# Final output stage: where the second gate's rows, post-norm weights and output tiles sit in SBUF, when they are loaded, and which semaphores count the output stores

A Trainium2 kernel in raw Bass, reviewed for correctness before it was run.

## The reference

~~~python
import math
import jax, jax.numpy as jnp
from jax import lax
import numpy as np
D_MODEL = 2048
BATCH = 1
SEQ = 256
DEPTH = 1
DEC_BATCH = 1
DEC_SEQ = 256
PAST_LEN = 128
RET_HEADS = 8
RET_DK = 128
RET_DV = 128
RET_QK = RET_HEADS * RET_DK
RET_WIDTH = RET_HEADS * RET_DV
CHUNK = 128
DIFF_HEADS = 8
DIFF_DQK = 64
DIFF_DV = 128
DIFF_QK = DIFF_HEADS * 2 * DIFF_DQK
DIFF_WIDTH = DIFF_HEADS * DIFF_DV
Q_BLOCK = 128
MIX_WIDTH = RET_WIDTH + DIFF_WIDTH
P_IN = 2 * RET_QK + 2 * RET_WIDTH + 2 * DIFF_QK + DIFF_WIDTH
PEER_HEADS = 8
PEER_NKEYS = 128
PEER_N = PEER_NKEYS * PEER_NKEYS
PEER_QDIM = 256
PEER_TOPK = 16
TOKEN_BLOCK = 128
EPS = 1e-6
kernel_name = "hybrid_retention_diffattn_peer_encoder"
def _rmsnorm(x, w):
    xf = x.astype(jnp.float32)
    y = xf * lax.rsqrt(jnp.mean(xf * xf, axis=-1, keepdims=True) + EPS)
    return (y * w.astype(jnp.float32)).astype(x.dtype)
def _modulate(h, shift, scale):
    return h * (1 + scale[:, None, :]) + shift[:, None, :]
def _retention_direction(q, k, v, log_gamma, strict):
    b, nh, t, dk = q.shape
    dv = v.shape[-1]
    nc = t // CHUNK
    dt = q.dtype
    qc = q.reshape(b, nh, nc, CHUNK, dk)
    kc = k.reshape(b, nh, nc, CHUNK, dk)
    vc = v.reshape(b, nh, nc, CHUNK, dv)
    lg = log_gamma.astype(jnp.float32)[:, None]
    pos = jnp.arange(CHUNK, dtype=jnp.float32)
    rel = pos[:, None] - pos[None, :]
    mask = (rel > 0) if strict else (rel >= 0)
    intra_decay = jnp.where(mask[None], jnp.exp(lg[:, :, None] * jnp.maximum(rel, 0.0)[None]), 0.0).astype(dt)
    scores = jnp.einsum("bhncd,bhnsd->bhncs", qc, kc) * intra_decay[None, :, None]
    intra = jnp.einsum("bhncs,bhnsv->bhncv", scores, vc)
    k_decay = jnp.exp(lg * (CHUNK - pos)[None]).astype(dt)
    chunk_kv = jnp.einsum("bhnsd,hs,bhnsv->nbhdv", kc, k_decay, vc)
    chunk_decay = jnp.exp(lg[:, 0] * CHUNK).astype(dt)[None, :, None, None]
    def step(state, kv_c):
        return state * chunk_decay + kv_c, state
    _, prev = lax.scan(step, jnp.zeros((b, nh, dk, dv), dt), chunk_kv)
    q_decay = jnp.exp(lg * pos[None]).astype(dt)
    cross = jnp.einsum("bhncd,hc,nbhdv->bhncv", qc, q_decay, prev)
    return (intra + cross).reshape(b, nh, t, dv)
def _hybrid_mixer(h, w_in, w_out, ret_decay_fwd, ret_decay_bwd, ret_gn_w,
                  lam_q1, lam_k1, lam_q2, lam_k2, diff_subln_w, layer_idx):
    b, t, _ = h.shape
    f32 = jnp.float32
    proj = h @ w_in
    sizes = (RET_QK, RET_QK, RET_WIDTH, RET_WIDTH, DIFF_QK, DIFF_QK, DIFF_WIDTH)
    points = [int(p) for p in np.cumsum(sizes)[:-1]]
    rq, rk, rv, rg, dq, dk, dv = jnp.split(proj, points, axis=-1)
    def heads(z, nh, d):
        return z.reshape(b, t, nh, d).transpose(0, 2, 1, 3)
    q = heads(rq, RET_HEADS, RET_DK)
    k = heads(rk, RET_HEADS, RET_DK) * (RET_DK ** -0.5)
    v = heads(rv, RET_HEADS, RET_DV)
    lg_f = jax.nn.log_sigmoid(ret_decay_fwd.astype(f32))
    lg_b = jax.nn.log_sigmoid(ret_decay_bwd.astype(f32))
    o_f = _retention_direction(q, k, v, lg_f, False)
    o_b = jnp.flip(_retention_direction(jnp.flip(q, 2), jnp.flip(k, 2), jnp.flip(v, 2), lg_b, True), 2)
    o = (o_f + o_b).astype(f32)
    mu = jnp.mean(o, axis=-1, keepdims=True)
    var = jnp.mean(jnp.square(o - mu), axis=-1, keepdims=True)
    o = (o - mu) * lax.rsqrt(var + EPS)
    o = o.transpose(0, 2, 1, 3).reshape(b, t, RET_WIDTH) * ret_gn_w.astype(f32)
    ret_out = (jax.nn.silu(rg.astype(f32)) * o).astype(h.dtype)
    lam_init = 0.8 - 0.6 * math.exp(-0.3 * layer_idx)
    lam = (jnp.exp(jnp.sum(lam_q1.astype(f32) * lam_k1.astype(f32)))
           - jnp.exp(jnp.sum(lam_q2.astype(f32) * lam_k2.astype(f32))) + lam_init)
    qd = dq.reshape(b, t, DIFF_HEADS, 2, DIFF_DQK).transpose(0, 2, 3, 1, 4)
    kd = dk.reshape(b, t, DIFF_HEADS, 2, DIFF_DQK).transpose(0, 2, 3, 1, 4)
    vd = heads(dv, DIFF_HEADS, DIFF_DV)
    nq = t // Q_BLOCK
    qb = jnp.moveaxis(qd.reshape(b, DIFF_HEADS, 2, nq, Q_BLOCK, DIFF_DQK), 3, 0)
    slopes = 2.0 ** (-8.0 * jnp.arange(1, DIFF_HEADS + 1, dtype=f32) / DIFF_HEADS)
    kpos = jnp.arange(t, dtype=f32)
    def attend(args):
        qi, start = args
        s = jnp.einsum("bhmqd,bhmkd->bhmqk", qi, kd).astype(f32) * (DIFF_DQK ** -0.5)
        qpos = start.astype(f32) + jnp.arange(Q_BLOCK, dtype=f32)
        dist = jnp.abs(qpos[:, None] - kpos[None, :])
        s = s - slopes[None, :, None, None, None] * dist[None, None, None]
        p = jax.nn.softmax(s, axis=-1)
        a = p[:, :, 0] - lam * p[:, :, 1]
        return jnp.einsum("bhqk,bhkv->bhqv", a.astype(vd.dtype), vd)
    od = lax.map(attend, (qb, jnp.arange(nq, dtype=jnp.int32) * Q_BLOCK))
    od = jnp.moveaxis(od, 0, 2).reshape(b, DIFF_HEADS, t, DIFF_DV).astype(f32)
    od = od * lax.rsqrt(jnp.mean(od * od, axis=-1, keepdims=True) + EPS) * diff_subln_w.astype(f32) * (1.0 - lam_init)
    diff_out = od.transpose(0, 2, 1, 3).reshape(b, t, DIFF_WIDTH).astype(h.dtype)
    return jnp.concatenate([ret_out, diff_out], axis=-1) @ w_out
def _peer(h, w_query, sub_keys, u_tab, v_tab):
    b, t, d = h.shape
    xf = h.reshape(b * t // TOKEN_BLOCK, TOKEN_BLOCK, d)
    def block(xb):
        q = (xb @ w_query).reshape(TOKEN_BLOCK, PEER_HEADS, 2, PEER_QDIM // 2)
        s = jnp.einsum("nhpd,hpkd->nhpk", q, sub_keys).astype(jnp.float32)
        sv, si = lax.top_k(s, PEER_TOPK)
        cand = sv[:, :, 0, :, None] + sv[:, :, 1, None, :]
        cidx = si[:, :, 0, :, None] * PEER_NKEYS + si[:, :, 1, None, :]
        cand = cand.reshape(TOKEN_BLOCK, PEER_HEADS, PEER_TOPK * PEER_TOPK)
        cidx = cidx.reshape(TOKEN_BLOCK, PEER_HEADS, PEER_TOPK * PEER_TOPK)
        top_s, top_pos = lax.top_k(cand, PEER_TOPK)
        eidx = jnp.take_along_axis(cidx, top_pos, axis=-1).reshape(TOKEN_BLOCK, PEER_HEADS * PEER_TOPK)
        g = jax.nn.softmax(top_s, axis=-1).reshape(TOKEN_BLOCK, PEER_HEADS * PEER_TOPK)
        u = u_tab[eidx]
        hid = jax.nn.gelu(jnp.einsum("nd,ned->ne", xb, u), approximate=False)
        w = (g * hid.astype(jnp.float32)).astype(xb.dtype)
        return jnp.einsum("ne,ned->nd", w, v_tab[eidx])
    return lax.map(block, xf).reshape(b, t, d)
def _layer(x, c, l, ada_w, ada_b, mix_pre_w, mix_post_w, ffn_pre_w, ffn_post_w,
           w_in, w_out, ret_decay_fwd, ret_decay_bwd, ret_gn_w,
           diff_lambda_q1, diff_lambda_k1, diff_lambda_q2, diff_lambda_k2, diff_subln_w,
           peer_w_query, peer_sub_keys, peer_u, peer_v):
    mod = jax.nn.silu(c) @ ada_w[l] + ada_b[l]
    sh1, sc1, g1, sh2, sc2, g2 = jnp.split(mod, 6, axis=-1)
    h = _modulate(_rmsnorm(x, mix_pre_w[l]), sh1, sc1)
    o = _hybrid_mixer(h, w_in[l], w_out[l], ret_decay_fwd[l], ret_decay_bwd[l], ret_gn_w[l],
                      diff_lambda_q1[l], diff_lambda_k1[l], diff_lambda_q2[l], diff_lambda_k2[l],
                      diff_subln_w[l], l)
    x = x + g1[:, None, :] * _rmsnorm(o, mix_post_w[l])
    h = _modulate(_rmsnorm(x, ffn_pre_w[l]), sh2, sc2)
    o = _peer(h, peer_w_query[l], peer_sub_keys[l], peer_u[l], peer_v[l])
    return x + g2[:, None, :] * _rmsnorm(o, ffn_post_w[l])
def setup_inputs(seed: int = 0) -> dict:
    key = jax.random.key(seed)
    ks = jax.random.split(key, 32)
    f32 = jnp.float32
    nrm = lambda k, shape, s: jax.random.normal(k, shape, f32) * s
    base_logit = jnp.log(2.0 ** (5.0 + jnp.arange(RET_HEADS, dtype=f32)) - 1.0)
    return {
        "x_prompt": nrm(ks[0], (BATCH, SEQ, D_MODEL), 1.0),
        "x_sample": nrm(ks[1], (DEC_BATCH, DEC_SEQ, D_MODEL), 1.0),
        "c_prompt": nrm(ks[2], (BATCH, D_MODEL), 1.0),
        "c_sample": nrm(ks[3], (DEC_BATCH, D_MODEL), 1.0),
        "ada_w": nrm(ks[4], (DEPTH, D_MODEL, 6 * D_MODEL), 0.5 * D_MODEL ** -0.5),
        "ada_b": nrm(ks[5], (DEPTH, 6 * D_MODEL), 0.02),
        "mix_pre_w": 1.0 + nrm(ks[6], (DEPTH, D_MODEL), 0.02),
        "mix_post_w": 1.0 + nrm(ks[7], (DEPTH, D_MODEL), 0.02),
        "ffn_pre_w": 1.0 + nrm(ks[8], (DEPTH, D_MODEL), 0.02),
        "ffn_post_w": 1.0 + nrm(ks[9], (DEPTH, D_MODEL), 0.02),
        "w_in": nrm(ks[10], (DEPTH, D_MODEL, P_IN), D_MODEL ** -0.5),
        "w_out": nrm(ks[11], (DEPTH, MIX_WIDTH, D_MODEL), MIX_WIDTH ** -0.5),
        "ret_decay_fwd": base_logit[None] + nrm(ks[12], (DEPTH, RET_HEADS), 0.1),
        "ret_decay_bwd": base_logit[None] + nrm(ks[13], (DEPTH, RET_HEADS), 0.1),
        "ret_gn_w": 1.0 + nrm(ks[14], (DEPTH, RET_WIDTH), 0.02),
        "diff_lambda_q1": nrm(ks[15], (DEPTH, DIFF_DQK), 0.1),
        "diff_lambda_k1": nrm(ks[16], (DEPTH, DIFF_DQK), 0.1),
        "diff_lambda_q2": nrm(ks[17], (DEPTH, DIFF_DQK), 0.1),
        "diff_lambda_k2": nrm(ks[18], (DEPTH, DIFF_DQK), 0.1),
        "diff_subln_w": 1.0 + nrm(ks[19], (DEPTH, DIFF_DV), 0.02),
        "peer_w_query": nrm(ks[20], (DEPTH, D_MODEL, PEER_HEADS * PEER_QDIM), D_MODEL ** -0.5),
        "peer_sub_keys": nrm(ks[21], (DEPTH, PEER_HEADS, 2, PEER_NKEYS, PEER_QDIM // 2), (PEER_QDIM // 2) ** -0.5),
        "peer_u": nrm(ks[22], (DEPTH, PEER_N, D_MODEL), D_MODEL ** -0.5),
        "peer_v": nrm(ks[23], (DEPTH, PEER_N, D_MODEL), D_MODEL ** -0.5),
    }
def reference(x_prompt, x_sample, c_prompt, c_sample, ada_w, ada_b, mix_pre_w, mix_post_w,
              ffn_pre_w, ffn_post_w, w_in, w_out, ret_decay_fwd, ret_decay_bwd, ret_gn_w,
              diff_lambda_q1, diff_lambda_k1, diff_lambda_q2, diff_lambda_k2, diff_subln_w,
              peer_w_query, peer_sub_keys, peer_u, peer_v):
    def run(x, c):
        for l in range(DEPTH):
            x = _layer(x, c, l, ada_w, ada_b, mix_pre_w, mix_post_w, ffn_pre_w, ffn_post_w,
                       w_in, w_out, ret_decay_fwd, ret_decay_bwd, ret_gn_w,
                       diff_lambda_q1, diff_lambda_k1, diff_lambda_q2, diff_lambda_k2, diff_subln_w,
                       peer_w_query, peer_sub_keys, peer_u, peer_v)
        return x
    y_prompt = run(x_prompt, c_prompt)
    y_sample = run(x_sample, c_sample)
    return (y_prompt, y_sample)
_drawn_inputs = setup_inputs
def setup_inputs(seed=0):
    import zlib
    import numpy as np
    out = dict(_drawn_inputs(seed))
    spreads = {}
    factors = {'ffn_post_w': 8.0, 'ret_gn_w': 2.908}
    for name, (base, spread) in spreads.items():
        noise = np.random.default_rng([zlib.crc32(name.encode()), seed]).standard_normal(out[name].shape)
        drawn = base * np.exp(spread * noise) if base else spread * noise
        out[name] = __import__('jax').numpy.asarray(drawn.astype(out[name].dtype))
    for name, factor in factors.items():
        out[name] = (out[name] * factor).astype(out[name].dtype)
    return out
~~~

## The kernel before

This version passed the check below.

Parts that the change does not touch are left out, as marked.

~~~python
import math
import numpy as np
P = 128
D = 2048
KD = D // P
SEQ = 256
GROUPS = 2
TPG = SEQ // P
NT = GROUPS * TPG
T = NT * P
HEADS = 8
DQK = 64
MODS = 6
NB = 512
ADA_BLOCKS = 2 * D // NB
LATE = (MODS - 2) * KD
PIECE = D // 2
PIECES = 2 * LATE // 8
WT = KD * P
WV = KD // 4 * 3 * P
EPS = 1e-6
LAM_INIT = 0.8 - 0.6 * math.exp(-0.3 * 0)
PEER_HEADS = 8
NKEYS = 128
TOPK = 16
SLOTS = PEER_HEADS * TOPK
WOC = 256
RSQRT_MAGIC = 0x5F3759DF
LOWEST = -3.0e38
GATHERED = 1
DT = NT - GATHERED
ND = DT * P
RING = 4
HALF = D // 2
PAIRS = NKEYS // 2
def build_program(nc, x, ct, c_rows, ada_w, ada_wt, ada_b, rows, w_t, w_v, w_o, w_q, keys_t, decay, lams, post1, pre2, post2,
                  u_t, u_tab, v_tab, ident_c, dist_c, alibi_c, iota_c, out, mod_d, silu_d, mix_d, g_d, w_d):
    import concourse.bass as bass
    from concourse import mybir
    from contextlib import ExitStack
    f32, i32, u32, f32r = mybir.dt.float32, mybir.dt.int32, mybir.dt.uint32, mybir.dt.float32r
    ALU, ACT, AX = mybir.AluOpType, mybir.ActivationFunctionType, mybir.AxisListType.X
    ds = bass.ds
    with ExitStack() as ctx:
        def sbuf(name, shape, dtype=f32):
            return ctx.enter_context(nc.sbuf_tensor("sb_" + name, shape, dtype))
        def semaphore(name):
            return ctx.enter_context(nc.semaphore(name))
# ... lines 49 to 52 left out
        big_x, big_h, big_m, big_w = (arena[:, a:a + n] for a, n in zip((X0, H0, M0, W0), sizes))
        small = sbuf("small", [P, 11264])
        def placed(name, at, shape, dtype=f32):
            return nc.alloc_sbuf_tensor_at("sb_" + name, shape, dtype, offset=base + 4 * at)
# ... lines 57 to 70 left out
        def carver(arena):
# ... lines 72 to 76 left out
            return take
        take = carver(small)
        k_t, q_t, dk_t, dq_t = (take(T) for _ in range(4))
        vd = take(NT * 2 * P).rearrange("p (t m c) -> p t m c", t=NT, m=2)
# ... lines 81 to 84 left out
        decay_tab = take(384)
        ret_p = take(GROUPS * 512).rearrange("p (g s t) -> p g s t", g=GROUPS, s=TPG)
        soft = take(4 * 512).rearrange("p (u m k) -> p u m k", u=4, m=2)
        attn = take(4 * SEQ).rearrange("p (u k) -> p u k", u=4)
        attn_t = take(4 * SEQ).rearrange("p (u s q) -> p u s q", u=4, s=TPG)
        alibi = take(2 * SEQ).rearrange("p (t k) -> p t k", t=TPG)
        take = carver(small)
        keys_sb = take(2 * PEER_HEADS * NKEYS)
        qt_sb = take(2 * T).rearrange("p (m t) -> p m t", m=2)
# ... lines 94 to 96 left out
        slot_keys = take(2 * NT * SLOTS).rearrange("p (m t s) -> p m t s", m=2, t=NT)
        eidx = small[:, 8192:8704].bitcast(u32).rearrange("p (t s) -> p t s", t=NT)
        gates = small[:, 8704:9216].rearrange("p (t s) -> p t s", t=NT)
        mod_rows = small[0:GROUPS, 0:2 * NB].rearrange("g (r n) -> g r n", r=2)
        cols_in = small[:, 6 * NB + 256:6 * NB + 384]
        lam_in = small[:, 6 * NB:6 * NB + 4 * DQK].rearrange("p (v d) -> p v d", v=4)
        bias_rows = small[0:GROUPS, 3 * NB:5 * NB].rearrange("g (r n) -> g r n", r=2)
        ada_ring = [big_w[:, 0:8192], big_h]
        silu_r, silu_re = (small[0:GROUPS * KD, a:a + P] for a in (4096, 4096 + P))
        silu_b = big_x[:, 0:GROUPS * D].rearrange("p (g d) -> p g d", g=GROUPS)
        col_ring = big_x[:, GROUPS * D:GROUPS * D + 4 * PIECE].rearrange("p (r d) -> p r d", r=4)
        ada_ring = [a.rearrange("p (k n) -> p k n", k=KD) for a in ada_ring]
        mix_hi = rounded("mix_hi", X0, [P, KD, T])
        mix_lo = rounded("mix_lo", M0, [P, KD, T])
        post1_sb, pre2_sb = (small[:, i * D:(i + 1) * D] for i in (1, 2))
        coefs = [[big_w[:, i * D:(i + 1) * D] for i in (4, 5, 6)], [small[:, 3 * D:4 * D], small[:, 4 * D:5 * D], big_w[:, 0:D]]]
        wq_ring = [big_w[:, 4096:8192], big_w[:, 8192:12288]]
        wq_ring = [w.rearrange("p (k n) -> p k n", k=KD) for w in wq_ring]
        h2_t = placed("h2_t", M0, [P, KD, T])
        gather_ring = small[:, 0:RING * D].rearrange("p (r d) -> p r d", r=RING)
        by_slot = small[:, 0:3 * ND].rearrange("p (v n) -> p v n", v=3)
        hot = small[:, 2048:6144].rearrange("p (r v x k) -> p r v x k", r=4, v=2, x=4)
        table_sb = arena[:, H0 + D:H0 + D + NKEYS * P].rearrange("p (i n) -> p i n", i=NKEYS)
        at = H0 + D
        raw_ring = placed("raw_ring", at, [P, 2, D])
        at += 2 * D
        g_ring = arena[:, at:at + 2 * ND].rearrange("p (r n) -> p r n", r=2)
        gelu_sb = arena[:, at + 2 * ND:at + 4 * ND].rearrange("p (r n) -> p r n", r=2)
        w_ring = arena[:, at + 4 * ND:at + 6 * ND].rearrange("p (r n) -> p r n", r=2)
        at += 6 * ND
        raw_hi = rounded("raw_hi", at, [P, 2, D])
        raw_lo = rounded("raw_lo", at + 2 * D, [P, 2, D])
        at = W0 + D
        h2_hi = rounded("h2_hi", at, [P, KD, ND])
        h2_lo = rounded("h2_lo", at + KD * ND, [P, KD, ND])
        wraw_ring = placed("wraw_ring", at, [P, 2, 2, ND])
        w_hi = rounded("w_hi", at + 4 * ND, [P, 2, 2, ND])
        w_lo = rounded("w_lo", at + 8 * ND, [P, 2, 2, ND])
        y_dense = arena[:, at + 12 * ND:at + 12 * ND + DT * D].rearrange("p (t d) -> p t d", t=DT)
        acc = big_h[:, 0:D]
        gate2_sb, post2_sb, out_sb, out2_sb = (small[:, i * D:(i + 1) * D] for i in range(4))
        take = carver(tiny)
        ss_x = take(8)
        rstd_x = take(8)
        nt_a, nt_b, nt_y = take(8), take(8), take(8)
        silu_c = take(2 * KD)
        silu_e = take(2 * KD)
        lg_all = take(2 * HEADS)
        lg_t = [take(2 * HEADS) for _ in range(3)]
        lg_h = take(2)
        lam_dot = take(4)
        lam = take(2)
        bn6 = take(NT * 6).rearrange("p (t s) -> p t s", t=NT)
        mv = take(NT * 2).rearrange("p (t s) -> p t s", t=NT)
        nmax = take(4 * 2).rearrange("p (u m) -> p u m", u=4)
        esum = take(4 * 2).rearrange("p (u m) -> p u m", u=4)
        coef = take(4 * 2).rearrange("p (u m) -> p u m", u=4)
        iota = sbuf("iota", [P, NKEYS])
        iota16 = iota[:, 0:TOPK]
        stage = [take(RING).bitcast(u32) for _ in range(2)]
        hid = take(RING)
        ss_out = take(4)
        dif_ss = take(4)
        sub_w = take(1)
        hid_all = take(SLOTS)
        mod_cols = hid_all.rearrange("p (g c) -> p g c", g=GROUPS)
        mod_part = take(4 * 8).rearrange("p (s g c) -> p s g c", s=2, g=GROUPS)
        ret_out = sbuf("ret_out", [P, 8 * P])
        h_tmp = ret_out[:, :].rearrange("p (r t) -> p r t", r=2)
        take = carver(ret_out)
        ret_o = take(NT * P).rearrange("p (t c) -> p t c", t=NT)
        diff_o = take(NT * P).rearrange("p (t c) -> p t c", t=NT)
        tops = sbuf("tops", [P, PIECE])
        products = tops[:, :]
        mod_bias, mod_late = tops[:, 0:P], tops[:, P:2 * P]
        take = carver(tops)
        top_v = take(2 * NT * TOPK).rearrange("p (m t k) -> p m t k", m=2, t=NT)
        top_i = take(2 * NT * TOPK).bitcast(u32).rearrange("p (m t k) -> p m t k", m=2, t=NT)
        top_if = take(2 * NT * TOPK).rearrange("p (m t k) -> p m t k", m=2, t=NT)
        best_v = take(NT * TOPK).rearrange("p (t k) -> p t k", t=NT)
        best_p = take(NT * TOPK).bitcast(u32).rearrange("p (t k) -> p t k", t=NT)
        part_u = take(NT * TOPK).bitcast(u32)
        part_f = take(NT * TOPK)
        pick = take(2 * NT * TOPK).rearrange("p (m t k) -> p m t k", m=2, t=NT)
        soft_e = take(NT * TOPK)
        pair_id = take(NT * TOPK).rearrange("p (t k) -> p t k", t=NT)
        psum = ctx.enter_context(nc.psum_tensor("ps_all", [P, 8 * NB], f32))
        def bank(i):
            return psum[:, i * NB:(i + 1) * NB]
        names = """consts rows_in x_in cols_in sumsq silu_e silu colsT cols_ev a1_cols lg_e lam_e lg_rdy
            silu_rows silu_out silu_in col_in0 col_in1 col_in2 col_in3 col_a col_used late_cols late_t late_row late_out bias_in
            ada_in0 ada_in1 ada_mm ada_row mod_out0 mod_out1 xs xtr h_tmp h_high h_low
            w_in0 w_in1 w_high w_low mix_out mix_in alibi_in proj proj_ev gate
            dlog dtab ret_s ret_pd ret_v ret_n dif_s dif_sd dif_m dif_e dif_c dif_t dif_te dif_v dif_sq dif_n out_t out_te
            mix_hi mix_lo wo_half wo_mm wo_act wo_dve coef_in gate1_in shift2_in coef o_sq x1 x1_sq h2 grp_done h2tr h2tr_ev
            wq_in0 wq_in1 key_in q_mm q_ev sc_mm sc_dve gl_in gl_exp eidx_rdy
            h2_hi h2_lo g_fin bs_t bs_ev g_ones g_hot g_mm g_ev g_out g_quarter0 g_quarter1 g_quarter2 g_quarter3 ru_in0 ru_in1 rg_in0 rg_in1 raw_hi raw_lo up_mm gelu w_rdy w_out0 w_out1
            h2_ps stage gr_in0 gr_in1 gr_in2 gr_in3 gr_used hid_rdy hid_gelu slot_w
            rv_in0 rv_in1 rw_in0 rw_in1 whi wlo down_mm down_ev acc_sq y y_out fin_in
            dve act spare""".split()
        S = {n: semaphore("s_" + n) for n in names}
        block = ctx.enter_context(nc.Block())
        def wait(eng, name, value):
            if not isinstance(value, int) or value > 0:
                eng.wait_ge(S[name], value)
        def wait_alone(eng, name, value):
            wait(eng, name, value)
            eng.sem_inc(S["spare"], 1)
        PRE1, GN, SUB = 4 * KD, 5 * KD, 5 * KD + HEADS
        MOD_ROWS = 2 * 2 * KD
        def groups_of(unit):
            return unit // TPG, unit % TPG
        @block.sync
        def _(sp):
            sp.dma_start(silu_c, ct).then_inc(S["consts"], 16)
            sp.dma_start(silu_r, c_rows).then_inc(S["consts"], 16)
            sp.dma_start(ident[:, :], ident_c).then_inc(S["consts"], 16)
            sp.dma_start(iota[:, :], iota_c).then_inc(S["consts"], 16)
            sp.dma_start(lg_all, decay.partition_broadcast(P)).then_inc(S["rows_in"], 16)
            sp.dma_start(lam_in, lams.partition_broadcast(P)).then_inc(S["rows_in"], 16)
            sp.dma_start(cols_in[MOD_ROWS:MOD_ROWS + KD + HEADS + 1, :], rows).then_inc(S["cols_in"], 16)
            def ada_load(n, r):
                sp.dma_start(ada_ring[r], ada_w[ds(n, 1)].rearrange("a p k n -> p (a k) n")).then_inc(S[f"ada_in{r}"], 16)
                sp.dma_start(bias_rows[:, r, :], ada_b[:, ds(n * NB, NB)].partition_broadcast(GROUPS)).then_inc(S[f"ada_in{r}"], 16)
            def mod_store(n, r):
                sp.wait_ge(S["ada_row"], n + 1)
                sp.dma_start(mod_d[:, ds(n * NB, NB)], mod_rows[:, r, :]).then_inc(S[f"mod_out{r}"], 16)
            for r in range(2):
                ada_load(r, r)
# ... lines 226 to 237 left out
            sp.wait_ge(S["silu_out"], 16)
            for g in range(GROUPS):
                sp.dma_start(cols_in[g * 2 * KD:(g + 1) * 2 * KD, :],
                             mod_d[g, 0:2 * D].rearrange("(r c) -> r c", c=P)).then_inc(S["cols_in"], 16)
            def piece_load(h, n):
                wait(sp, "w_low", 8 * h + n - 1)
                if n < 4:
                    sp.dma_start(w_raw[:, n % 2, :], w_t[ds(h, 1), n].rearrange("a p k c -> p (a k c)")).then_inc(S[f"w_in{n % 2}"], 16)
                else:
                    sp.dma_start(w_raw[:, n % 2, 0:WV], w_v[ds(h, 1), n - 4].rearrange("a p k c -> p (a k c)"))\
                        .then_inc(S[f"w_in{n % 2}"], 16)
# ... lines 249 to 275 left out
            sp.wait_ge(S["xtr"], KD)
            for g in range(GROUPS):
                sp.dma_start(silu_b[:, g, :], silu_d[g:g + 1, :].partition_broadcast(P)).then_inc(S["silu_in"], 16)
            sp.wait_ge(S["silu_in"], 32)
            head_loads(0, first=True)
# ... lines 281 to 293 left out
            def coef_load(g, n):
                v = (2, 4, 3)[n]
                return sp.dma_start(coefs[g][n], mod_d[g:g + 1, v * D:(v + 1) * D].partition_broadcast(P))
            def mix_load(heads):
                sp.wait_ge(S["mix_out"], 32 * heads.stop)
# ... lines 299 to 302 left out
            sp.wait_ge(S["col_used"], HEADS * PIECES)
            for g in range(GROUPS):
                sp.dma_start(mod_bias[g * LATE:(g + 1) * LATE, :], ada_b[0, 2 * D:MODS * D].rearrange("(c p) -> c p", p=P))\
                    .then_inc(S["bias_in"], 16)
            mix_store(HEADS - 1)
            mix_load(slice(HEADS - 1, HEADS))
            sp.wait_ge(S["late_row"], 1)
            for g in range(GROUPS):
                sp.dma_start(mod_d[g, 2 * D:MODS * D].rearrange("(c p) -> c p", p=P), mod_late[g * LATE:(g + 1) * LATE, :])\
                    .then_inc(S["late_out"], 16)
            sp.wait_ge(S["late_out"], 32)
            sp.wait_ge(S["out_te"], 2 * HEADS)
            sp.dma_start(post1_sb, post1.partition_broadcast(P)).then_inc(S["coef_in"], 16)
            sp.dma_start(pre2_sb, pre2.partition_broadcast(P)).then_inc(S["coef_in"], 16)
            for g, n in ((1, 0), (1, 1), (0, 2)):
                coef_load(g, n).then_inc(S["coef_in"], 16)
# ... lines 319 to 361 left out
                u_load(r + 2, r)
            with sp.Fori(1, NKEYS // 2 - 1) as i:
                for r in range(2):
                    u_load(2 * i + r + 2, r)
                    g_load(2 * i + r, r)
                    up_store(2 * i + r - 2, r)
            for r in range(2):
                g_load(NKEYS - 2 + r, r)
                up_store(NKEYS - 4 + r, r)
            for r in range(2):
                up_store(NKEYS - 2 + r, r)
            for r in range(2):
                sp.wait_ge(S[f"w_out{r}"], 16 * NKEYS // 2)
            def down_loads(half, m, r, n):
                wait(sp, "raw_lo", NKEYS + n - 1)
                v = v_tab[ds(m * 2 * P, 2 * P), ds(half * HALF, HALF)].rearrange("(e p) d -> p e d", e=2)
                sp.dma_start(raw_ring[:, r, :].rearrange("p (e d) -> p e d", e=2), v).then_inc(S[f"rv_in{r}"], 16)
                wait(sp, "wlo", n - 1)
                sp.dma_start(wraw_ring[:, r, :, :], w_d[ds(2 * m, 2)].rearrange("e p n -> p e n")).then_inc(S[f"rw_in{r}"], 16)
            sp.wait_ge(S["up_mm"], NKEYS)
            for r in range(2):
                down_loads(0, r, r, r)
            with sp.Fori(1, PAIRS // 2) as i:
                for r in range(2):
                    down_loads(0, 2 * i + r, r, 2 * i + r)
            with sp.Fori(0, PAIRS // 2) as i:
                for r in range(2):
                    down_loads(1, 2 * i + r, r, PAIRS + 2 * i + r)
            sp.wait_ge(S["gr_used"], 2 * SLOTS + RING)
            sp.dma_start(post2_sb, post2.partition_broadcast(P)).then_inc(S["fin_in"], 16)
            for t in range(NT):
                g = t // TPG
                if t % TPG == 0:
                    wait(sp, "y", t)
                    sp.dma_start(gate2_sb, mod_d[g:g + 1, 5 * D:6 * D].partition_broadcast(P)).then_inc(S["fin_in"], 16)
                sp.wait_ge(S["y"], t + 1)
                sp.dma_start(out[t * P:(t + 1) * P, :], out2_sb if t % 2 else out_sb).then_inc(S["y_out"], 16)
            sp.wait_ge(S["y_out"], 16 * NT)
        @block.tensor
        def _(pe):
            mm = nc.tensor.matmul
            def ada_block(i, r):
                n = i * 2 + r
                wait(pe, f"ada_in{r}", 32 * (i + 1))
                wait(pe, "ada_row", n - 1)
                for k in range(KD):
                    last = mm(bank(r)[0:GROUPS, :], silu_c[:, k * GROUPS:(k + 1) * GROUPS], ada_ring[r][:, k, :],
                              start=k == 0, stop=k == KD - 1)
                last.then_inc(S["ada_mm"], 1)
            pe.wait_ge(S["silu"], 1)
            for r in range(2):
                ada_block(0, r)
            with pe.Fori(1, ADA_BLOCKS // 2) as i:
                for r in range(2):
                    ada_block(i, r)
            pe.wait_ge(S["consts"], 64)
            pe.wait_ge(S["cols_in"], 48)
            n_rows = MOD_ROWS + KD + HEADS + 1
            nc.tensor.transpose(bank(3)[:, 0:n_rows], cols_in[0:n_rows, :], ident[0:n_rows, 0:n_rows]).then_inc(S["colsT"], 1)
            pe.wait_ge(S["xs"], NT)
            for k in range(KD):
                wait(pe, "h_tmp", k - 3)
                for t in range(NT):
                    last = nc.tensor.transpose(bank(4 + k % 4)[:, t * P:(t + 1) * P],
                                               x_sb[:, t, k * P:(k + 1) * P], ident[:, :])
                last.then_inc(S["xtr"], 1)
            def split_products(b, parts, start, stop):
                (a_hi, a_lo), (b_hi, b_lo) = parts
# ... lines 430 to 432 left out
            def project(h, n):
                wait(pe, "w_low", 8 * h + n + 1)
                r = n % 2
                if n < 4:
                    wait(pe, "gate", 4 * (h - 1) + n + 1)
                    for k in range(KD):
                        c = slice(k * P, (k + 1) * P)
                        last = split_products(bank(n), ((w_high[:, r, c], w_low[:, r, c]), (h_hi[:, k, :], h_lo[:, k, :])),
                                              k == 0, k == KD - 1)
                else:
                    for t in range(NT):
                        if n == 4:
# ... lines 445 to 458 left out
            def dif_scores(a, u):
                g, m = groups_of(u)
                wait(pe, "proj_ev", 8 * a + 4)
                if u < 2:
                    wait(pe, "dif_n", 4 * (a - 1) + u + 3)
                else:
                    wait(pe, "ret_pd", 2 * a + u - 1)
                b = bank(6 + u if u < 2 else 2 + u)
                for t in range(g * TPG, (g + 1) * TPG):
                    last = mm(b[:, t % TPG * SEQ:(t % TPG + 1) * SEQ], dq_t[m * DQK:(m + 1) * DQK, t * P:(t + 1) * P],
# ... lines 469 to 479 left out
            def dif_transposes(a, u):
                wait(pe, "dif_c", 4 * a + u + 1)
                if u < 2:
                    wait(pe, "dif_sd", 4 * a + u + 3)
                else:
                    wait(pe, "dif_te", 4 * a + u - 1)
                for s in range(TPG):
                    last = nc.tensor.transpose(bank(4 + u % 2)[:, s * P:(s + 1) * P], attn[:, u, s * P:(s + 1) * P], ident[:, :])
                last.then_inc(S["dif_t"], 1)
            def dif_values(a, u):
                g, qt = groups_of(u)
                wait(pe, "dif_te", 4 * a + u + 1)
                if u < 2:
                    wait(pe, "ret_n", 2 * a + u + 1)
                else:
                    wait(pe, "dif_n", 4 * a + u - 1)
                for s in range(TPG):
# ... lines 497 to 499 left out
            def out_transposes(a, w):
                wait(pe, "dif_te", 4 * a + 3 + w)
                if w == 0:
                    wait(pe, "ret_n", 2 * a + 2)
                else:
                    wait(pe, "dif_n", 4 * a + 4)
                src = diff_o if w else ret_o
                for t in range(NT):
                    last = nc.tensor.transpose(bank(4 + w)[:, t * P:(t + 1) * P], src[:, t, :], ident[:, :])
# ... lines 509 to 560 left out
            with pe.Fori(1, D // WOC // 2) as i:
                for r in range(2):
                    wait(pe, "wo_dve" if r else "wo_act", NT * i)
                    wo_block(2 * i + r, r)
            pe.wait_ge(S["wo_act"], NT * D // WOC // 2)
# ... lines 566 to 621 left out
            def down_pair(n, r, first, final):
                wait(pe, "raw_lo", NKEYS + n + 1)
                wait(pe, "wlo", n + 1)
                for e in range(2):
                    start, stop = first and e == 0, final and e == 1
                    for t in range(DT):
                        toks = slice(t * P, (t + 1) * P)
                        hi, lo = w_hi[:, r, e, toks], w_lo[:, r, e, toks]
                        for w, vs in ((hi, raw_hi), (hi, raw_lo), (lo, raw_hi)):
                            for b in range(2):
                                cols_ = slice(e * HALF + b * NB, e * HALF + (b + 1) * NB)
                                last = mm(bank(2 * t + b), w, vs[:, r, cols_], start=start and w is hi and vs is raw_hi,
                                          stop=stop and w is lo)
                last.then_inc(S["down_mm"], 1)
            for half in range(2):
                if half:
                    pe.wait_ge(S["down_ev"], 2 * DT)
                for r in range(2):
                    down_pair(half * PAIRS + r, r, r == 0, False)
# ... lines 641 to 646 left out
        def _(act):
# ... lines 648 to 674 left out
            def evacuate(h, n):
                wait(act, "proj", 8 * h + min(n + 1, 4) if n < 4 else 8 * h + 8)
                if n < 4:
                    wait(act, "ret_s" if n < 2 else "dif_s", 2 * h if n < 2 else 4 * h)
                    dst = (k_t, q_t, dk_t, dq_t)[n]
                    acti(dst, bank(n), ACT.Copy, scale=P ** -0.5 if n == 0 else 1.0).then_inc(S["proj_ev"], 1)
                else:
                    t = n - 4
# ... lines 683 to 762 left out
            def wo_high(b, half):
                wait(act, f"w_in{half}", 16 * (4 * HEADS + b + 1))
                if not (isinstance(b, int) and b == 0):
                    wait(act, "wo_mm" if half else "wo_half", NT * b if half else b)
                acti(w_high[:, half, :], w_raw[:, half, :], ACT.Copy).then_inc(S["w_high"], 1)
            def wo_turn(i, last=False):
# ... lines 769 to 850 left out
            def down_parts(n, r, uses):
                wait(act, "down_mm", n - 1)
                high_part(n, r, "rv", 16 * (uses + 1)).then_inc(S["raw_hi"], 1)
                wait(act, f"rw_in{r}", 16 * (uses + 1))
                acti(w_hi[:, r, :, :], wraw_ring[:, r, :, :], ACT.Copy).then_inc(S["whi"], 1)
            def down_evacuate(half):
                act.wait_ge(S["down_mm"], (half + 1) * PAIRS)
                for t in range(DT):
                    last = acti(y_dense[:, t, half * HALF:(half + 1) * HALF], psum[:, 2 * t * NB:2 * (t + 1) * NB], ACT.Copy)
                    last.then_inc(S["down_ev"], 2)
            for r in range(2):
                down_parts(r, r, 0)
# ... lines 863 to 871 left out
            down_evacuate(1)
            act.wait_ge(S["down_ev"], 4 * DT)
            act.wait_ge(S["gr_used"], 2 * SLOTS + RING)
            for t in range(NT):
                wait(act, "acc_sq", t)
                acti(junk, acc if t == 0 else y_dense[:, t - 1, :], ACT.Square, accum_out=ss_out[:, t:t + 1]).then_inc(S["acc_sq"], 1)
        @block.vector
        def _(dve):
# ... lines 880 to 885 left out
            class Chain:
                def __init__(self, before, turn, per_turn):
                    self.base, self.n, self.per_turn = turn * per_turn + before, 0, per_turn
                def __call__(self, ins, alone=False):
                    self.n += 1
                    ins.then_inc(S["dve"], 1)
                    (wait_alone if alone else wait)(dve, "dve", self.base + self.n)
                def done(self):
                    assert self.n == self.per_turn, self.n
# ... lines 895 to 901 left out
            RSQRT = 14
# ... lines 903 to 933 left out
            def ada_row(i, r):
                wait(dve, "ada_mm", i * 2 + r + 1)
                wait(dve, f"mod_out{r}", 16 * i)
                vec.tensor_tensor(mod_rows[:, r, :], bank(r)[0:GROUPS, :], bias_rows[:, r, :], ALU.add).then_inc(S["ada_row"], 1)
            for r in range(2):
                ada_row(0, r)
# ... lines 940 to 1002 left out
            def ret_norm(a, g, link):
# ... lines 1004 to 1011 left out
                link(vec.tensor_scalar(nt_a[:, 0:TPG], mv[:, g * TPG:(g + 1) * TPG, 1], EPS, None, ALU.add))
                rsqrt(link, nt_y[:, 4:4 + TPG], nt_a[:, 0:TPG], nt_y[:, 0:TPG], nt_b[:, 0:TPG])
                for tt in range(TPG):
                    t = g * TPG + tt
                    last = vec.tensor_scalar(ret_o[:, t, :], bank(6 + g)[:, tt * P:(tt + 1) * P], mv[:, t, 0:1],
                                             nt_y[:, 4 + tt:5 + tt], ALU.subtract, ALU.mult)
                link(last)
                vec.tensor_tensor(ret_o[:, g * TPG:(g + 1) * TPG, :], ret_o[:, g * TPG:(g + 1) * TPG, :],
                                  gate[:, g * TPG:(g + 1) * TPG, :], ALU.mult).then_inc(S["ret_n"], 1)
            def dif_norm(a, pair, link):
                wait(dve, "dif_sq", 4 * a + 2 * pair + 2)
                wait(dve, "out_t", 2 * a)
                link(vec.tensor_scalar(nt_a[:, 0:2], dif_ss[:, 2 * pair:2 * pair + 2], 1.0 / P, EPS, ALU.mult, ALU.add))
                rsqrt(link, nt_y[:, 4:6], nt_a[:, 0:2], nt_y[:, 0:2], nt_b[:, 0:2])
                for j in range(2):
                    vec.tensor_scalar(diff_o[:, 2 * pair + j, :], bank(6 + j)[:, 0:P], nt_y[:, 4 + j:5 + j], None, ALU.mult)\
                        .then_inc(S["dif_n"], 1)
            def silu_gate(h, t, link):
# ... lines 1030 to 1033 left out
            def late_pieces(h, pieces):
                for n in pieces:
                    c, half, place = n // 2, n % 2, n % 4
                    w = col_ring[:, place, :]
                    silu = [silu_b[:, g, half * PIECE:(half + 1) * PIECE] for g in range(GROUPS)]
                    wait(dve, f"col_in{place}", 16 * (h * (PIECES // 4) + n // 4 + 1))
                    wait(dve, "col_used", h * PIECES + n)
# ... lines 1041 to 1085 left out
            PER_HEAD = 1 + 4 + 8 + 2 * (3 + RSQRT + 1) + 2 * (1 + RSQRT) + 8 + 2
# ... lines 1087 to 1114 left out
            link(vec.tensor_scalar(nt_a[:, 0:NT], ss_x[:, 0:NT], 1.0 / D, EPS, ALU.mult, ALU.add))
            rsqrt(link, rstd_x[:, 0:NT], nt_a[:, 0:NT], nt_y[:, 0:NT], nt_b[:, 0:NT])
            for g in range(GROUPS):
                gate1_sb, scale2_sb, shift2_sb = coefs[g]
                dve.wait_ge(S["coef"], 2 * GROUPS)
                if g:
                    dve.wait_ge(S["shift2_in"], 16)
# ... lines 1122 to 1128 left out
                link(vec.tensor_scalar(nt_a[:, 0:TPG], ss_x[:, tiles], 1.0 / D, EPS, ALU.mult, ALU.add))
                rsqrt(link, rstd_x[:, tiles], nt_a[:, 0:TPG], nt_y[:, 0:TPG], nt_b[:, 0:TPG])
                for tt in range(TPG):
                    t = g * TPG + tt
# ... lines 1133 to 1151 left out
            def route_head(i, r, link):
# ... lines 1153 to 1165 left out
                for m in range(2):
                    op, by = (ALU.bitwise_and, TOPK - 1) if m else (ALU.logical_shift_right, 4)
                    link(vec.tensor_scalar(part_u, best_p.rearrange("p t k -> p (t k)"), by, None, op))
                    link(vec.tensor_copy(part_f, part_u))
# ... lines 1170 to 1180 left out
            PER_ROUTE = 3 * 3 + 4 + 10 + 1 + 0
# ... lines 1182 to 1235 left out
            with dve.Fori(1, SLOTS // RING) as i:
                for j in range(RING):
                    n = i * RING + j
                    wait(dve, "up_mm", n - 1)
                    low_part(n, j % 2)
                    dot(i, j)
                    up_weights(n - 2, j % 2, i * 2 + j // 2 - 1)
                dots_done(i)
            for r in range(2):
                up_weights(NKEYS - 2 + r, r, NKEYS // 2 - 1)
            vec.memset(acc, 0.0)
            dve.wait_ge(S["hid_gelu"], 1)
            link(vec.tensor_tensor(hid_all, hid_all, gates[:, 0, :], ALU.mult))
            def down_low(n, r):
                wait(dve, "down_mm", n - 1)
                low_part(NKEYS + n, r)
                wait(dve, "whi", n + 1)
                vec.tensor_tensor(w_lo[:, r, :, :], wraw_ring[:, r, :, :], w_hi[:, r, :, :].bitcast(f32), ALU.subtract).then_inc(S["wlo"], 1)
            def accumulate(i, j):
                wait(dve, f"gr_in{j}", 16 * (SLOTS // RING + i + 1))
                wait_alone(dve, "gr_used", SLOTS + RING + i * RING + j)
                vec.scalar_tensor_tensor(acc, gather_ring[:, j, :], hid_all[:, ds(i * RING + j, 1)], acc, ALU.mult, ALU.add)\
                    .then_inc(S["gr_used"], 1)
            for j in range(RING):
                down_low(j, j % 2)
                accumulate(0, j)
            with dve.Fori(1, SLOTS // RING) as i:
                for j in range(RING):
                    down_low(i * RING + j, j % 2)
                    accumulate(i, j)
            dve.wait_ge(S["acc_sq"], NT)
            link(vec.tensor_scalar(nt_a[:, 0:NT], ss_out[:, 0:NT], 1.0 / D, EPS, ALU.mult, ALU.add))
            rsqrt(link, nt_y[:, 4:4 + NT], nt_a[:, 0:NT], nt_y[:, 0:NT], nt_b[:, 0:NT])
            for t in range(NT):
                y = acc if t == 0 else y_dense[:, t - 1, :]
                o = out2_sb if t % 2 else out_sb
                if t % TPG == 0:
                    dve.wait_ge(S["fin_in"], 16 * (2 + t // TPG))
                    link(vec.tensor_tensor(gate2_sb, gate2_sb, post2_sb, ALU.mult))
                wait(dve, "y_out", 16 * (t - 1))
                link(vec.scalar_tensor_tensor(o, y, nt_y[:, 4 + t:5 + t], gate2_sb, ALU.mult, ALU.mult))
                vec.tensor_tensor(o, o, x_sb[:, t, :], ALU.add).then_inc(S["y"], 1)
        @block.gpsimd
        def _(pool):
            def gathers(table, before, i, parity):
                nc.gpsimd.tensor_copy(stage[parity], eidx[:, 0, ds(i * RING, RING)]).then_inc(S["stage"], 1)
                wait_alone(pool, "stage", before + i + 1)
                for j in range(RING):
                    wait_alone(pool, "gr_used", (before + i) * RING + j + 1)
                    pool.indirect_dma_start(out=gather_ring[:, j, :], out_offset=None, in_=table,
                                            in_offset=bass.IndirectOffsetOnAxis(ap=stage[parity][:, j:j + 1], axis=0))\
                        .then_inc(S[f"gr_in{j}"], 16)
            with pool.Fori(0, HEADS) as h:
                for n in range(8):
                    wait(pool, "w_high", 8 * h + n + 1)
                    w = WT if n < 4 else WV
                    nc.gpsimd.tensor_tensor(w_low[:, n % 2, 0:w], w_raw[:, n % 2, 0:w], w_high[:, n % 2, 0:w].bitcast(f32), ALU.subtract)\
                        .then_inc(S["w_low"], 1)
            with pool.Fori(0, D // WOC) as b:
                for half in range(2):
                    wait(pool, "w_high", 8 * HEADS + 2 * b + half + 1)
                    nc.gpsimd.tensor_tensor(w_low[:, half, :], w_raw[:, half, :], w_high[:, half, :].bitcast(f32), ALU.subtract)\
                        .then_inc(S["w_low"], 1)
            with pool.Fori(0, DT * P // 16) as i:
                for s in range(4):
                    wait_alone(pool, "g_ones", i * 4 + s + 1)
                    gate_of = by_slot[:, 2, ds(i * 16 + s * 4, 4)].unsqueeze(2).to_broadcast([P, 4, NKEYS])
                    nc.gpsimd.tensor_tensor(hot[:, s, 1, :, :], hot[:, s, 1, :, :], gate_of, ALU.mult).then_inc(S["g_hot"], 1)
            for r in range(2):
                pool.wait_ge(S[f"ru_in{r}"], 16)
            pool.wait_ge(S["g_mm"], DT * P // 4 + 4)
# ... lines 1307 to 1311 left out
_INS = ["x", "ct", "c_rows", "ada_w", "ada_wt", "ada_b", "rows", "w_t", "w_v", "w_o", "w_q", "keys_t", "decay", "lams", "post1", "pre2", "post2",
        "u_t", "u_tab", "v_tab", "ident", "dist", "alibi", "iota"]
def constants():
# ... lines 1315 to 1321 left out
    return {"ident": np.eye(P, dtype=np.float32), "dist": dist, "alibi": alibi,
            "iota": np.tile(np.arange(NKEYS, dtype=np.float32), (P, 1))}
def lay_out(i):
# ... lines 1325 to 1328 left out
    a = {
        "x": np.concatenate([i["x_prompt"][0], i["x_sample"][0]], 0),
        "ct": np.concatenate([i["c_prompt"], i["c_sample"]], 0).reshape(GROUPS, KD, P).transpose(2, 1, 0).reshape(P, -1),
        "c_rows": np.concatenate([i["c_prompt"], i["c_sample"]], 0).reshape(GROUPS * KD, P),
        "ada_w": blocks(i["ada_w"][0][:, 0:2 * D], NB),
        "ada_wt": i["ada_w"][0][:, 2 * D:].T.reshape(HEADS, 8, P, 2, PIECE),
# ... lines 1335 to 1348 left out
def kernel(**inputs):
# ... lines 1350 to 1355 left out
    for name in _INS:
        a = np.ascontiguousarray(laid[name])
        arrays[f"in_{name}"] = a
        args.append(nc.dram_tensor(f"in_{name}", a.shape, mybir.dt.from_np(a.dtype), kind="ExternalInput").ap())
    out = nc.dram_tensor("out_0", (T, D), mybir.dt.float32, kind="ExternalOutput").ap()
    mod_d = nc.dram_tensor("mod_scratch", (GROUPS, MODS * D), mybir.dt.float32).ap()
    silu_d = nc.dram_tensor("silu_scratch", (GROUPS, D), mybir.dt.float32).ap()
    mix_d = nc.dram_tensor("mix_scratch", (2, HEADS, P, T), mybir.dt.float32).ap()
    g_d = nc.dram_tensor("table_scratch", (NKEYS, P, ND), mybir.dt.float32).ap()
    w_d = nc.dram_tensor("weights_scratch", (NKEYS, P, ND), mybir.dt.float32).ap()
    build_program(nc, *args, out, mod_d, silu_d, mix_d, g_d, w_d)
    got = run_bass_kernel_spmd(nc, [arrays], core_ids=[0]).results[0]["out_0"]
    return got[0:SEQ][None], got[SEQ:T][None]
~~~

## The change

The last stage scales each token tile by its reciprocal RMS and by `gate2 * post2`, adds the residual and stores the tile. The change gives each of the two groups its own gate buffer, loads both gates together with `post2` as soon as the gather ring is free, and forms both products before waiting for the sums of squares. The output stores get one semaphore per output buffer, so a wait for a buffer counts only that buffer's stores.

~~~diff
--- before.py
+++ after.py
@@ -133,9 +133,10 @@
         w_hi = rounded("w_hi", at + 4 * ND, [P, 2, 2, ND])
         w_lo = rounded("w_lo", at + 8 * ND, [P, 2, 2, ND])
         y_dense = arena[:, at + 12 * ND:at + 12 * ND + DT * D].rearrange("p (t d) -> p t d", t=DT)
         acc = big_h[:, 0:D]
-        gate2_sb, post2_sb, out_sb, out2_sb = (small[:, i * D:(i + 1) * D] for i in range(4))
+        post2_sb, out_sb, out2_sb = (small[:, i * D:(i + 1) * D] for i in range(3))
+        gate2_sb = [small[:, i * D:(i + 1) * D] for i in (3, 4)]
         take = carver(tiny)
         ss_x = take(8)
         rstd_x = take(8)
         nt_a, nt_b, nt_y = take(8), take(8), take(8)
@@ -191,9 +192,9 @@
             mix_hi mix_lo wo_half wo_mm wo_act wo_dve coef_in gate1_in shift2_in coef o_sq x1 x1_sq h2 grp_done h2tr h2tr_ev
             wq_in0 wq_in1 key_in q_mm q_ev sc_mm sc_dve gl_in gl_exp eidx_rdy
             h2_hi h2_lo g_fin bs_t bs_ev g_ones g_hot g_mm g_ev g_out g_quarter0 g_quarter1 g_quarter2 g_quarter3 ru_in0 ru_in1 rg_in0 rg_in1 raw_hi raw_lo up_mm gelu w_rdy w_out0 w_out1
             h2_ps stage gr_in0 gr_in1 gr_in2 gr_in3 gr_used hid_rdy hid_gelu slot_w
-            rv_in0 rv_in1 rw_in0 rw_in1 whi wlo down_mm down_ev acc_sq y y_out fin_in
+            rv_in0 rv_in1 rw_in0 rw_in1 whi wlo down_mm down_ev acc_sq y y_out0 y_out1 fin_in
             dve act spare""".split()
         S = {n: semaphore("s_" + n) for n in names}
         block = ctx.enter_context(nc.Block())
         def wait(eng, name, value):
@@ -388,16 +389,15 @@
                 for r in range(2):
                     down_loads(1, 2 * i + r, r, PAIRS + 2 * i + r)
             sp.wait_ge(S["gr_used"], 2 * SLOTS + RING)
             sp.dma_start(post2_sb, post2.partition_broadcast(P)).then_inc(S["fin_in"], 16)
+            for g in range(GROUPS):
+                sp.dma_start(gate2_sb[g], mod_d[g:g + 1, 5 * D:6 * D].partition_broadcast(P)).then_inc(S["fin_in"], 16)
             for t in range(NT):
-                g = t // TPG
-                if t % TPG == 0:
-                    wait(sp, "y", t)
-                    sp.dma_start(gate2_sb, mod_d[g:g + 1, 5 * D:6 * D].partition_broadcast(P)).then_inc(S["fin_in"], 16)
                 sp.wait_ge(S["y"], t + 1)
-                sp.dma_start(out[t * P:(t + 1) * P, :], out2_sb if t % 2 else out_sb).then_inc(S["y_out"], 16)
-            sp.wait_ge(S["y_out"], 16 * NT)
+                sp.dma_start(out[t * P:(t + 1) * P, :], out2_sb if t % 2 else out_sb).then_inc(S[f"y_out{t % 2}"], 16)
+            for r in range(2):
+                sp.wait_ge(S[f"y_out{r}"], 16 * NT // 2)
         @block.tensor
         def _(pe):
             mm = nc.tensor.matmul
             def ada_block(i, r):
@@ -1262,19 +1262,19 @@
             with dve.Fori(1, SLOTS // RING) as i:
                 for j in range(RING):
                     down_low(i * RING + j, j % 2)
                     accumulate(i, j)
+            dve.wait_ge(S["fin_in"], 16 * (1 + GROUPS))
+            for g in range(GROUPS):
+                link(vec.tensor_tensor(gate2_sb[g], gate2_sb[g], post2_sb, ALU.mult))
             dve.wait_ge(S["acc_sq"], NT)
             link(vec.tensor_scalar(nt_a[:, 0:NT], ss_out[:, 0:NT], 1.0 / D, EPS, ALU.mult, ALU.add))
             rsqrt(link, nt_y[:, 4:4 + NT], nt_a[:, 0:NT], nt_y[:, 0:NT], nt_b[:, 0:NT])
             for t in range(NT):
                 y = acc if t == 0 else y_dense[:, t - 1, :]
                 o = out2_sb if t % 2 else out_sb
-                if t % TPG == 0:
-                    dve.wait_ge(S["fin_in"], 16 * (2 + t // TPG))
-                    link(vec.tensor_tensor(gate2_sb, gate2_sb, post2_sb, ALU.mult))
-                wait(dve, "y_out", 16 * (t - 1))
-                link(vec.scalar_tensor_tensor(o, y, nt_y[:, 4 + t:5 + t], gate2_sb, ALU.mult, ALU.mult))
+                wait(dve, f"y_out{t % 2}", 16 * (t // 2))
+                link(vec.scalar_tensor_tensor(o, y, nt_y[:, 4 + t:5 + t], gate2_sb[t // TPG], ALU.mult, ALU.mult))
                 vec.tensor_tensor(o, o, x_sb[:, t, :], ALU.add).then_inc(S["y"], 1)
         @block.gpsimd
         def _(pool):
             def gathers(table, before, i, parity):
~~~

## The check

The check is the build for the chip, then a run in the instruction-level simulator with its race detector on. The run must end, and the outputs must be finite and agree with the reference within bounds. The ways it can end:

A. it passes
B. a data race: two accesses to the same memory (SBUF, PSUM or DRAM) that nothing orders, a PSUM bank conflict among them
C. a semaphore race: a wait that different increments can meet, or an increment or clear that is not ordered with a wait and can change what the wait sees
D. deadlock or hang: instructions wait on each other for ever, whether the build finds the cycle, the simulator stops, or the run times out
E. NaN or inf turns up in an output or on the way
F. wrong values: finite, but they differ from the reference by more than the check allows
G. a read of memory that was never written or still holds another tile's data, or an access out of bounds
H. the build refuses the kernel: no space, an operand or instruction that the hardware rules do not allow, or a check of the builder such as low-precision accumulation
I. the chip stops the program with an error

## The review, before the run

**New addresses, the place of least trust.** `small` is 11264 columns wide.
- `post2_sb` takes 0:2048, `out_sb` 2048:4096, `out2_sb` 4096:6144.
- The gates take 6144:8192 and 8192:10240, so everything is in bounds.
- The first four areas lie inside `gather_ring` (0:8192). The second gate lies on `eidx` (8192:8704) and `gates` (8704:9216), which the old layout never touched here.

**Is `eidx` dead?** Its last reader is Pool's `tensor_copy(stage[parity], eidx[:, 0, ...])`.
- Pool waits on `stage` before it issues the gathers. The gathers raise `gr_in{j}`, `accumulate` waits on all four, and each accumulate raises `gr_used`.
- SP loads only after `sp.wait_ge(S["gr_used"], 2 * SLOTS + RING)`, the value after the last of the 128 accumulates. The read is therefore ordered before the DMA write.

**Is `gates` dead?** DVE reads `gates[:, 0, :]` into `hid_all` before the first `accumulate`, under `link`. That is ahead of the final `gr_used`. The dense tiles' gates appear to feed only `by_slot`, long before the up phase ends.

**Gather ring.** The final `gr_used` covers the reads of all four slots, so loads into 0:2048 and 6144:8192 are safe. DVE's writes to `out_sb` and `out2_sb` follow its own ring reads, with linked operations between.

**`junk`.** ACT writes it during the squares, concurrently with the new gate loads, and its definition is not shown.
- The old code already loaded 0:4096 at this moment, so `junk` is not there.
- In the mixer's tail `small` holds `post1`, `pre2` and two of the three buffers of `coefs[1]` over 2048:10240. A 2048-wide scratch shared with those squares would have no room there.
- An overlap with 6144:10240 is therefore unlikely, but no visible line excludes it.

**`fin_in`.** Three DMAs add 48 in all. DVE waits once for `16 * (1 + GROUPS)` = 48, which no partial completion can meet. The old load of the second gate, gated on `y`, is gone along with the reuse of its buffer.

**`y_out0` / `y_out1`.** Tiles 0 and 2 use the first, tiles 1 and 3 the second.
- DVE waits for 0, 0, 16, 16. Before tile 2 only store 0 has been able to add to `y_out0`, since store 2 needs `y` ≥ 3. Tile 3 is symmetric.
- The closing waits are `16 * NT // 2` = 32 each, matching two stores each.
- This suits the Trainium skill's DMA page, which says two transfers in flight should not share one semaphore.

**Deadlock.** DVE now waits for `fin_in` before `acc_sq`. SP's loads need only `gr_used`, which DVE has already completed, and the earlier `down_loads` need `raw_lo` and `wlo`, also already issued. ACT's squares do not wait for `fin_in`. No cycle arises.

**Chain counts.** The two gate products, one scalar operation, the RSQRT steps and four scaled outputs stay the same in number; only their order moves. Each product is linked, so the later `scalar_tensor_tensor` sees finished values.

**Indices and numerics.** `gate2_sb[t // TPG]` gives group 0 to tiles 0 and 1 and group 1 to tiles 2 and 3. The source `5 * D:6 * D` and the arithmetic are unchanged. `mod_d` was complete once SP waited for `late_out`.

**Resources.** The name list grows from 143 to 144 semaphores, below the 256 that the Trainium skill's overview gives. No new SBUF is allocated.

Chances: A 0.88, B 0.06, C 0.01, D 0.01, E 0.005, F 0.015, G 0.01, H 0.01, I 0.0

Forecast: A

## The result

The version passed the check.

## An earlier try

An earlier version of this change failed with a semaphore race:

~~~text
SemaphoreRace: DVE (I-7796) waits for semaphore $238 s_y_out >= 16, which can be met by SP (I-831) (incremented it to 16) and also by SP (I-833) (incremented it to 32): on hardware the wait may pass after either.
~~~

From that version to this one:

~~~diff
--- before.py
+++ after.py
@@ -187,19 +187,19 @@
         names = """consts rows_in x_in cols_in sumsq silu_e silu colsT cols_ev a1_cols lg_e lam_e lg_rdy
             silu_rows silu_out silu_in col_in0 col_in1 col_in2 col_in3 col_a col_used late_cols late_t late_row late_out bias_in
             ada_in0 ada_in1 ada_mm ada_row mod_out0 mod_out1 xs xtr h_tmp h_high h_low
             w_in0 w_in1 w_high w_low mix_out mix_in alibi_in proj proj_ev gate
             dlog dtab ret_s ret_pd ret_v ret_n dif_s dif_sd dif_m dif_e dif_c dif_t dif_te dif_v dif_sq dif_n out_t out_te
             mix_hi mix_lo wo_half wo_mm wo_act wo_dve coef_in gate1_in shift2_in coef o_sq x1 x1_sq h2 grp_done h2tr h2tr_ev
             wq_in0 wq_in1 key_in q_mm q_ev sc_mm sc_dve gl_in gl_exp eidx_rdy
             h2_hi h2_lo g_fin bs_t bs_ev g_ones g_hot g_mm g_ev g_out g_quarter0 g_quarter1 g_quarter2 g_quarter3 ru_in0 ru_in1 rg_in0 rg_in1 raw_hi raw_lo up_mm gelu w_rdy w_out0 w_out1
             h2_ps stage gr_in0 gr_in1 gr_in2 gr_in3 gr_used hid_rdy hid_gelu slot_w
-            rv_in0 rv_in1 rw_in0 rw_in1 whi wlo down_mm down_ev acc_sq y y_out fin_in
+            rv_in0 rv_in1 rw_in0 rw_in1 whi wlo down_mm down_ev acc_sq y y_out0 y_out1 fin_in
             dve act spare""".split()
         S = {n: semaphore("s_" + n) for n in names}
         block = ctx.enter_context(nc.Block())
         def wait(eng, name, value):
             if not isinstance(value, int) or value > 0:
                 eng.wait_ge(S[name], value)
         def wait_alone(eng, name, value):
             wait(eng, name, value)
             eng.sem_inc(S["spare"], 1)
@@ -388,20 +388,21 @@
             with sp.Fori(0, PAIRS // 2) as i:
                 for r in range(2):
                     down_loads(1, 2 * i + r, r, PAIRS + 2 * i + r)
             sp.wait_ge(S["gr_used"], 2 * SLOTS + RING)
             sp.dma_start(post2_sb, post2.partition_broadcast(P)).then_inc(S["fin_in"], 16)
             for g in range(GROUPS):
                 sp.dma_start(gate2_sb[g], mod_d[g:g + 1, 5 * D:6 * D].partition_broadcast(P)).then_inc(S["fin_in"], 16)
             for t in range(NT):
                 sp.wait_ge(S["y"], t + 1)
-                sp.dma_start(out[t * P:(t + 1) * P, :], out2_sb if t % 2 else out_sb).then_inc(S["y_out"], 16)
-            sp.wait_ge(S["y_out"], 16 * NT)
+                sp.dma_start(out[t * P:(t + 1) * P, :], out2_sb if t % 2 else out_sb).then_inc(S[f"y_out{t % 2}"], 16)
+            for r in range(2):
+                sp.wait_ge(S[f"y_out{r}"], 16 * NT // 2)
         @block.tensor
         def _(pe):
             mm = nc.tensor.matmul
             def ada_block(i, r):
                 n = i * 2 + r
                 wait(pe, f"ada_in{r}", 32 * (i + 1))
                 wait(pe, "ada_row", n - 1)
                 for k in range(KD):
                     last = mm(bank(r)[0:GROUPS, :], silu_c[:, k * GROUPS:(k + 1) * GROUPS], ada_ring[r][:, k, :],
@@ -1265,19 +1266,19 @@
             dve.wait_ge(S["fin_in"], 16 * (1 + GROUPS))
             for g in range(GROUPS):
                 link(vec.tensor_tensor(gate2_sb[g], gate2_sb[g], post2_sb, ALU.mult))
             dve.wait_ge(S["acc_sq"], NT)
             link(vec.tensor_scalar(nt_a[:, 0:NT], ss_out[:, 0:NT], 1.0 / D, EPS, ALU.mult, ALU.add))
             rsqrt(link, nt_y[:, 4:4 + NT], nt_a[:, 0:NT], nt_y[:, 0:NT], nt_b[:, 0:NT])
             for t in range(NT):
                 y = acc if t == 0 else y_dense[:, t - 1, :]
                 o = out2_sb if t % 2 else out_sb
-                wait(dve, "y_out", 16 * (t - 1))
+                wait(dve, f"y_out{t % 2}", 16 * (t // 2))
                 link(vec.scalar_tensor_tensor(o, y, nt_y[:, 4 + t:5 + t], gate2_sb[t // TPG], ALU.mult, ALU.mult))
                 vec.tensor_tensor(o, o, x_sb[:, t, :], ALU.add).then_inc(S["y"], 1)
         @block.gpsimd
         def _(pool):
             def gathers(table, before, i, parity):
                 nc.gpsimd.tensor_copy(stage[parity], eidx[:, 0, ds(i * RING, RING)]).then_inc(S["stage"], 1)
                 wait_alone(pool, "stage", before + i + 1)
                 for j in range(RING):
                     wait_alone(pool, "gr_used", (before + i) * RING + j + 1)
~~~

## Which parts matter

Each of these was run through the same check:

- the change without its part at lines 1266 to 1266 (from `dve.wait_ge(S["acc_sq"], NT)`) of the kernel before: failed with a data race ("RaceCondition: Single-core race (core 0) / READ(sb_small) without proper synchronization with prior op WRITE(sb_small) that updates s_fin_in to 32, but this READ only waited on s_fin_in >= 0. The prior op is SDMA packets on HWDGE queue of SP (qSPDynamicHW) engines 0,1,2,3,4,5,6,7,8,9,10,11,12,13,14,15 (#949 on engine 0). / Prior Instruction I-828 :  SP DMACopy out=[dt.float32@sb_small_set+6144:[[11264, 128], [1, 2048]]] in=[dt.float32@mod_scratch_set+10240:[[0, 128], [1, 2048]]] queue=qSPDynamicHW mode=Copy oob_is_err=True cce_op=AluOpType.bypass single_")

## Why

**Output stores and the buffers they read.** Tiles 0 and 2 share `out_sb`, and tiles 1 and 3 share `out2_sb`. Before DVE overwrites a buffer, the store that reads it must have finished.

The line is `wait(dve, f"y_out{t % 2}", 16 * (t // 2))`, which gives 0, 0, 16, 16. At tile 2, `y_out0` can hold only store 0's increment, because store 2 sits behind `sp.wait_ge(S["y"], t + 1)` with value 3, and DVE raises `y` to 3 only after this wait. Tile 3 is the same with `y_out1`. Each of these two waits for 16 therefore has exactly one store that can meet it. The closing waits are 32, the sum of two stores each.

The earlier try decides this point. It kept one `y_out` and waited for `16 * (t - 1)`, which is 16 only at tile 2. `y` can reach 2 without that wait passing, so SP may have issued both stores 0 and 1. The tool reported that `s_y_out >= 16` "can be met by SP (I-831) (incremented it to 16) and also by SP (I-833) (incremented it to 32)". Passing on a mixture of both stores' increments would let DVE write tile 2 into `out_sb` while store 0 still reads it.

The kernel before used the same value and passed. There, DVE first waited for `fin_in` at 48, and the last 16 came from a gate load that SP issued after stores 0 and 1. Moving that load to the front took this wait out from between the stores and the `y_out` wait. This is a likely reason why the old count was accepted, but no run isolates it.

**Gate and post-norm loads.** Three DMAs raise `fin_in` to 48, and `dve.wait_ge(S["fin_in"], 16 * (1 + GROUPS))` waits for the whole sum. Without the part that holds this wait and the two products, the run failed with a data race. The read had "only waited on s_fin_in >= 0", and the write was the 2048-column load at `sb_small_set+6144`, which is `gate2_sb[0]`. So this wait is what orders that load before its reads. A wait for 32 would be the sort of partial count that the earlier try was refused for; that was not run.

**The new addresses.** `gate2_sb[0]` covers 6144:8192, inside `gather_ring`, and `gate2_sb[1]` covers 8192:10240, over `eidx` and `gates`. SP loads only after `sp.wait_ge(S["gr_used"], 2 * SLOTS + RING)`, which is 260. The last `accumulate` waits for 132 + 127 = 259 and raises it to 260, so all ring reads are done. Pool's read of `eidx` comes before the gathers those accumulates consumed, and `gates[:, 0, :]` was read before the first accumulate. Loading before this wait would let the new rows overwrite gathered data; not run.

**Progress.** DVE now waits for `fin_in` before `acc_sq`. SP's loads follow its `down_loads`, whose `raw_lo` and `wlo` counts DVE has already issued, and then need `gr_used`, which DVE has already raised. ACT's squares also wait for `gr_used`, and for `down_ev` and their own `acc_sq`, but not for `fin_in`. The run ended.

**Numbers.** `gate2_sb[t // TPG]` picks group 0 for tiles 0 and 1 and group 1 for tiles 2 and 3. The products have the same operands as before.

**Not settled.** No run isolates the overlay on `eidx` and `gates`. The place of `junk`, which ACT writes during the loads, is on a line left out; the run with the detector reported no conflict.

## On a chip

The pass says nothing about a run on a chip, and none is shown. The Trainium skill's DMA page says that one DMA runs on up to sixteen engines that finish independently and each add to the semaphore; by the code's counts each of DVE's `y_out` waits for 16 has one possible store, the closing waits need both stores and the `fin_in` wait needs all 48, so that behaviour should not open these waits early. This rests on the skill page and the code.

## The review in hindsight

The forecast was right. The deciding step was "Before tile 2 only store 0 has been able to add to `y_out0`, since store 2 needs `y` ≥ 3", which is the property that the earlier try lacked. The `fin_in` total of 48 was the other load-bearing step. The run without the wait and the products confirms that a wait on `fin_in` is needed; it does not test the count.

The review did not ask why the old single count had been acceptable, and so did not link moving the gate load with the need to split `y_out`. Its resource line was also looser than the evidence. It compared 144 names with 256, but the tool numbers `s_y_out` as $238. `y_out` is the 139th name, so if numbers run in order the first is $100 and the last is now $243. That leaves about a dozen, which is an inference from one printed number.

The doubt about `junk` was fairly left open, since its definition is left out above.

## What to carry to other kernels

When a load or wait moves out of a loop, recheck every other wait in that loop, because the moved one may have been the only thing holding a count together. For each wait on a DMA semaphore, list every DMA that can be in flight on it together with the one waited for at that moment, and check that the wait asks for the sum that includes them all. In the earlier try, two alternating buffers whose stores shared one semaphore failed, although the kernel before shared one and passed with another wait in the loop; one semaphore per buffer passed.
